# A change to a kernel

A Trainium2 kernel in raw Bass for eight cores. Each change is traced through the code before it is run; then its result is given, and at the end why.

## The reference

~~~python
import jax, jax.numpy as jnp
from jax import lax
import numpy as np
D_MODEL = 2048
BATCH = 8
SEQ = 2048
DEPTH = 1
HEAD_DIM = 128
N_HEADS_SB = 8
N_HEADS_FOX = 8
D_SB = N_HEADS_SB * HEAD_DIM
D_FOX = N_HEADS_FOX * HEAD_DIM
D_FF = -(-8 * D_MODEL // (3 * 256)) * 256
Q_BLOCK = 128
RMS_EPS = 1e-6
SPLIT_SIZES = (D_SB, D_SB, D_SB, D_FOX, D_FOX, D_FOX, N_HEADS_FOX, D_MODEL, D_MODEL)
SPLIT_POINTS = (D_SB, 2 * D_SB, 3 * D_SB,
                3 * D_SB + D_FOX, 3 * D_SB + 2 * D_FOX, 3 * D_SB + 3 * D_FOX,
                3 * D_SB + 3 * D_FOX + N_HEADS_FOX,
                3 * D_SB + 3 * D_FOX + N_HEADS_FOX + D_MODEL)
D_IN = 3 * D_SB + 3 * D_FOX + N_HEADS_FOX + 2 * D_MODEL
kernel_name = "hybrid_stickbreak_forgetting_gated_block"
def rms_norm(x, g):
    xf = x.astype(jnp.float32)
    y = xf * lax.rsqrt(jnp.mean(xf * xf, axis=-1, keepdims=True) + RMS_EPS)
    return (y * g.astype(jnp.float32)).astype(x.dtype)
def split_heads(t, n_heads):
    b, s, _ = t.shape
    return t.reshape(b, s, n_heads, HEAD_DIM).transpose(0, 2, 1, 3)
def merge_heads(t):
    b, h, s, d = t.shape
    return t.transpose(0, 2, 1, 3).reshape(b, s, h * d)
def stick_breaking_block(q_blk, k, v, q_start):
    tq, tk = q_blk.shape[2], k.shape[2]
    z = jnp.einsum("bhqd,bhkd->bhqk", q_blk, k).astype(jnp.float32) * (HEAD_DIM ** -0.5)
    t_idx = q_start + jnp.arange(tq)[:, None]
    s_idx = jnp.arange(tk)[None, :]
    mask = s_idx < t_idx
    log_keep = jnp.where(mask, jax.nn.log_sigmoid(-z), 0.0)
    between = lax.cumsum(log_keep, axis=3, reverse=True) - log_keep
    w = jnp.where(mask, jnp.exp(jax.nn.log_sigmoid(z) + between), 0.0)
    return jnp.einsum("bhqk,bhkd->bhqd", w.astype(v.dtype), v)
def forgetting_block(q_blk, k, v, cum_q, cum_k, q_start):
    tq, tk = q_blk.shape[2], k.shape[2]
    logits = jnp.einsum("bhqd,bhkd->bhqk", q_blk, k).astype(jnp.float32) * (HEAD_DIM ** -0.5)
    logits = logits + cum_q[..., :, None] - cum_k[..., None, :]
    t_idx = q_start + jnp.arange(tq)[:, None]
    s_idx = jnp.arange(tk)[None, :]
    logits = jnp.where(s_idx <= t_idx, logits, -jnp.inf)
    p = jax.nn.softmax(logits, axis=-1)
    return jnp.einsum("bhqk,bhkd->bhqd", p.astype(v.dtype), v)
def token_mixer(u, w_in, b_forget, w_branch_sb, w_branch_fox, w_out):
    s = u.shape[1]
    proj = u @ w_in
    q_sb, k_sb, v_sb, q_fx, k_fx, v_fx, f_logit, g_sb, g_fx = jnp.split(proj, SPLIT_POINTS, axis=-1)
    q_sb, k_sb, v_sb = (split_heads(t, N_HEADS_SB) for t in (q_sb, k_sb, v_sb))
    q_fx, k_fx, v_fx = (split_heads(t, N_HEADS_FOX) for t in (q_fx, k_fx, v_fx))
    log_f = jax.nn.log_sigmoid((f_logit + b_forget).astype(jnp.float32))
    cum = lax.cumsum(log_f.transpose(0, 2, 1), axis=2)
    outs_sb, outs_fx = [], []
    for i in range(s // Q_BLOCK):
        q0, q1 = i * Q_BLOCK, (i + 1) * Q_BLOCK
        outs_sb.append(stick_breaking_block(q_sb[:, :, q0:q1], k_sb[:, :, :q1], v_sb[:, :, :q1], q0))
        outs_fx.append(forgetting_block(q_fx[:, :, q0:q1], k_fx[:, :, :q1], v_fx[:, :, :q1],
                                        cum[:, :, q0:q1], cum[:, :, :q1], q0))
    o_sb = merge_heads(jnp.concatenate(outs_sb, axis=2))
    o_fx = merge_heads(jnp.concatenate(outs_fx, axis=2))
    merged = jax.nn.sigmoid(g_sb) * (o_sb @ w_branch_sb) + jax.nn.sigmoid(g_fx) * (o_fx @ w_branch_fox)
    return merged @ w_out
def swiglu(u, w_gate, w_up, w_down):
    return (jax.nn.silu(u @ w_gate) * (u @ w_up)) @ w_down
def setup_inputs(seed: int = 0) -> dict:
    key = jax.random.key(seed)
    ks = jax.random.split(key, 14)
    f32 = jnp.float32
    def dense(k, fan_in, fan_out):
        return jax.random.normal(k, (DEPTH, fan_in, fan_out), f32) * (fan_in ** -0.5)
    def gain(k):
        return 1.0 + 0.02 * jax.random.normal(k, (DEPTH, D_MODEL), f32)
    return {
        "x": jax.random.normal(ks[0], (BATCH, SEQ, D_MODEL), f32),
        "norm_mix_pre": gain(ks[1]),
        "norm_mix_post": gain(ks[2]),
        "w_in": dense(ks[3], D_MODEL, D_IN),
        "b_forget": 3.0 + 0.1 * jax.random.normal(ks[4], (DEPTH, N_HEADS_FOX), f32),
        "w_branch_sb": dense(ks[5], D_SB, D_MODEL),
        "w_branch_fox": dense(ks[6], D_FOX, D_MODEL),
        "w_out": dense(ks[7], D_MODEL, D_MODEL),
        "norm_ffn_pre": gain(ks[8]),
        "norm_ffn_post": gain(ks[9]),
        "w_ffn_gate": dense(ks[10], D_MODEL, D_FF),
        "w_ffn_up": dense(ks[11], D_MODEL, D_FF),
        "w_ffn_down": dense(ks[12], D_FF, D_MODEL),
    }
def reference(x, norm_mix_pre, norm_mix_post, w_in, b_forget, w_branch_sb, w_branch_fox, w_out,
              norm_ffn_pre, norm_ffn_post, w_ffn_gate, w_ffn_up, w_ffn_down):
    h = x
    for l in range(DEPTH):
        mix = token_mixer(rms_norm(h, norm_mix_pre[l]), w_in[l], b_forget[l],
                          w_branch_sb[l], w_branch_fox[l], w_out[l])
        h = h + rms_norm(mix, norm_mix_post[l])
        ff = swiglu(rms_norm(h, norm_ffn_pre[l]), w_ffn_gate[l], w_ffn_up[l], w_ffn_down[l])
        h = h + rms_norm(ff, norm_ffn_post[l])
    return h
~~~

## The kernel

This version passes the check below. Parts that the changes do not touch are left out, as marked.

~~~python
import numpy as np
import ml_dtypes
from contextlib import ExitStack
import concourse.bass as bass
import concourse.mybir as mybir
from concourse.bass_utils import run_bass_kernel_spmd
F32 = mybir.dt.float32
BF16 = mybir.dt.bfloat16
AF = mybir.ActivationFunctionType
ALU = mybir.AluOpType
D = 2048
S = 2048
NH = 8
DH = 128
DFF = 5632
DIN = 10248
KC = D // 128
FC = DFF // 128
NB = S // 128
NCH = S // 512
EPS = 1e-6
SCALE = DH ** -0.5
COL_F = 6144
COL_GSB = 6152
COL_GFX = 8200
EPOCH = 30000
class Res:
    __slots__ = ("name", "w", "rs")
    def __init__(self, name):
        self.name = name
        self.w = None
        self.rs = {}
class DSem:
    __slots__ = ("sem", "count")
    def __init__(self, sem):
        self.sem = sem
        self.count = 0
class Eng:
    def __init__(self, kb, name):
        self.kb = kb
        self.name = name
        self.sem = kb.new_sem("e_" + name)
        self.own_sems = {self.sem}
        self.count = 0
        self.waited = {}
        self.prog = []
    def wait(self, ev):
        sem, val = ev
        if self.waited.get(sem, 0) >= val:
            return
        self.prog.append(("w", sem, val))
        self.waited[sem] = val
    def tick(self):
        if self.count >= EPOCH:
            self.sem = self.kb.new_sem("e_" + self.name)
            self.own_sems.add(self.sem)
            self.count = 0
        self.count += 1
        return (self.sem, self.count)
# ... lines 60 to 72 left out
class KB:
    def __init__(self, nc, stack):
        self.nc = nc
        self.stack = stack
        self.nsem = 0
        self.pe = Eng(self, "pe")
        self.act = Eng(self, "act")
        self.dve = Eng(self, "dve")
        self.pool = Eng(self, "pool")
        self.sp = Eng(self, "sp")
    def new_sem(self, name):
        self.nsem += 1
        return self.stack.enter_context(self.nc.semaphore(f"{name}_{self.nsem}"))
    def dsem(self, name):
        return DSem(self.new_sem("d_" + name))
    @staticmethod
    def _deps(reads, writes):
        evs = []
        for r in reads:
            if r.w is not None:
                evs.append(r.w)
        for r in writes:
            if r.w is not None:
                evs.append(r.w)
            for s, v in r.rs.items():
                evs.append((s, v))
        return evs
    @staticmethod
    def _commit(ev, reads, writes):
        s, v = ev
        for r in reads:
            if r.rs.get(s, 0) < v:
                r.rs[s] = v
        for r in writes:
            r.w = ev
            r.rs = {}
    def op(self, E, meth, kw, reads=(), writes=()):
        return self.group(E, [(meth, kw)], reads, writes)
    def group(self, E, calls, reads=(), writes=()):
        for ev in self._deps(reads, writes):
            if E is self.pe and ev[0] in E.own_sems:
                continue
            E.wait(ev)
        ev = E.tick()
        E.prog.append(("o", list(calls), ev[0], 1))
        self._commit(ev, reads, writes)
        return ev
    def dma(self, Q, ds, out, in_, reads=(), writes=()):
        return self.dma_multi(Q, ds, [(out, in_)], reads, writes)
    def dma_multi(self, Q, ds, pairs, reads=(), writes=()):
        for ev in self._deps(reads, writes):
            Q.wait(ev)
        Q.prog.append(("o", [("dma_start", dict(out=o, in_=i)) for o, i in pairs], ds.sem, 16))
        ds.count += 16 * len(pairs)
        ev = (ds.sem, ds.count)
        self._commit(ev, reads, writes)
        return ev
class Alloc:
    BASE = 16512
    LIMIT = 16512 + 212736
    def __init__(self, nc):
        self.nc = nc
        self.top = self.BASE
        self.n = 0
        self.live = []
        self.dead = []
    def mark(self):
        return self.top
    def release(self, m):
        keep = []
        for it in self.live:
            (self.dead if it[0] >= m else keep).append(it)
        self.live = keep
        self.top = m
    def kill(self, res):
        keep = []
        for it in self.live:
            (self.dead if it[2] is res else keep).append(it)
        self.live = keep
    def register(self, off, end, res):
        for (o, e, r) in self.dead:
            if o < end and off < e:
                evs = list(r.rs.items())
                if r.w is not None:
                    evs.append(r.w)
                for s_, v in evs:
                    if res.rs.get(s_, 0) < v:
                        res.rs[s_] = v
        self.live.append((off, end, res))
    def alloc(self, name, shape, dtype):
        nbytes = int(np.prod(shape[1:])) * (2 if dtype == BF16 else 4)
        off = (self.top + 63) // 64 * 64
        assert off + nbytes <= self.LIMIT, f"SBUF overflow allocating {name}: {off + nbytes - self.LIMIT} over"
        self.top = off + nbytes
        self.last_off = off
        self.last_end = off + nbytes
        self.n += 1
        return self.nc.alloc_sbuf_tensor_at(f"{name}_{self.n}", shape, dtype, offset=off)
class Filler:
    def __init__(self, items, nticks):
        self.items = list(items)
        self.left = max(1, nticks)
        self.credit = 0.0
    def tick(self, w=1):
        if self.items:
            self.credit += len(self.items) * min(1.0, w / max(1, self.left))
        self.left -= w
        while self.credit >= 1.0 - 1e-9 and self.items:
            self.items.pop(0)()
            self.credit -= 1.0
    def burst(self, k):
        for _ in range(k):
            if self.items:
                self.items.pop(0)()
    def flush(self):
        while self.items:
            self.items.pop(0)()
class Slot:
    def __init__(self, kb, name, shape, dtype, dma=False):
        self.t = kb.al.alloc(name, shape, dtype)
        self.r = Res(name)
        kb.al.register(kb.al.last_off, kb.al.last_end, self.r)
        self.ds = kb.dsem(name) if dma else None
        self.kb = kb
        self.name = name
        self.off = kb.al.last_off
    def view(self, shape, dtype):
        kb = self.kb
        kb.al.n += 1
        return kb.nc.alloc_sbuf_tensor_at(f"{self.name}_v{kb.al.n}", shape, dtype, offset=self.off)
class WStream:
    def __init__(self, kb, stage, q):
        self.kb = kb
# ... lines 206 to 208 left out
        self.far = 1
        self.hold = False
        self.ce = kb.dve
        self.items = []
        self.at = []
        self.turn = 0
        self.nc = 0
        self.nu = 0
    def add(self, src, dst, own=False):
        self.items.append((src, dst, own))
    def queue(self, q):
        self.q = q
        for sl in self.stage:
            sl.ds = self.kb.dsem(sl.name)
    def load(self):
        sl = self.stage[self.turn % len(self.stage)]
        self.turn += 1
        src = self.items[len(self.at)][0]
        self.kb.dma(self.q, sl.ds, sl.t[:, :, :].rearrange("p a b -> p (a b)"),
                    src.rearrange("p a b -> p (a b)"), writes=[sl.r])
        self.at.append(sl)
    def pump(self):
        kb = self.kb
        while self.nc < len(self.items):
            src, dst, own = self.items[self.nc]
            if self.nc >= self.nu + (self.far if own else self.ahead):
                break
            if len(self.at) == self.nc:
                self.load()
            sl = self.at[self.nc]
            kb.op(self.ce, "tensor_copy", dict(out=dst.t[:, :, :].rearrange("p a b -> p (a b)"),
                                              in_=sl.t[:, :, :].rearrange("p a b -> p (a b)")),
                  reads=[sl.r], writes=[dst.r])
            self.nc += 1
        while not self.hold and len(self.at) < min(len(self.items), self.nc + len(self.stage)):
            self.load()
    def use(self):
        dst = self.items[self.nu][1]
        self.nu += 1
        self.pump()
        return dst
def build_nc(debug=None, upto=99):
    nc = bass.Bass("TRN2", target_bir_lowering=False)
    G = {}
    G["wqkv_t"] = nc.dram_tensor("wqkv_t", [48, 128, KC, 128], F32, kind="ExternalInput").ap()
    G["wf_t"] = nc.dram_tensor("wf_t", [128, KC, 8], F32, kind="ExternalInput").ap()
    G["wg_t"] = nc.dram_tensor("wg_t", [32, 128, KC, 128], F32, kind="ExternalInput").ap()
    G["wb_t"] = nc.dram_tensor("wb_t", [KC, 128, 2 * NH, 128], F32, kind="ExternalInput").ap()
    G["wo_t"] = nc.dram_tensor("wo_t", [16, 128, 4, 512], F32, kind="ExternalInput").ap()
    G["wfg_t"] = nc.dram_tensor("wfg_t", [FC, 128, KC, 128], F32, kind="ExternalInput").ap()
    G["wfu_t"] = nc.dram_tensor("wfu_t", [FC, 128, KC, 128], F32, kind="ExternalInput").ap()
    G["wfd_t"] = nc.dram_tensor("wfd_t", [44, 128, 4, 512], F32, kind="ExternalInput").ap()
    G["bf_d"] = nc.dram_tensor("bfg", [128, 128], F32, kind="ExternalInput").ap()
    G["cbf_d"] = nc.dram_tensor("cbf", [128, 3 * 128], BF16, kind="ExternalInput").ap()
    G["cf_d"] = nc.dram_tensor("cf32", [128, 4 * 128 + 1], F32, kind="ExternalInput").ap()
    G["x"] = nc.dram_tensor("x", [S, D], F32, kind="ExternalInput").ap()
    G["grow"] = nc.dram_tensor("grow", [4, 128, D], F32, kind="ExternalInput").ap()
    G["out"] = nc.dram_tensor("out", [S, D], F32, kind="ExternalOutput").ap()
    G["OTs"] = nc.dram_tensor("OTs", [2 * NH, DH, S], BF16).ap()
    G["Ls"] = nc.dram_tensor("Ls", [NH, NB, 128], F32).ap()
    G["mixs"] = nc.dram_tensor("mixs", [S, D], F32).ap()
    G["hs"] = nc.dram_tensor("hs", [S, D], F32).ap()
    G["u2s"] = nc.dram_tensor("u2s", [S, D], BF16).ap()
    G["ffs"] = nc.dram_tensor("ffs", [S, D], F32).ap()
    G["dbg"] = None
    if debug is not None:
        G["dbg"] = {k: nc.dram_tensor("dbg_" + k, shp, dt, kind="ExternalOutput").ap()
                    for k, (shp, dt) in debug.items()}
    with ExitStack() as top:
        arena = top.enter_context(nc.sbuf_tensor("arena", [128, 212736], mybir.dt.uint8))
        kb = KB(nc, top)
        kb.al = Alloc(nc)
        banks = []
        pairs = []
        for i in range(4):
            t = top.enter_context(nc.psum_tensor(f"ps{i}", [128, 1024], F32))
            rs = [Res(f"ps{i}_{j}") for j in range(2)]
            banks += [(t[:, j * 512:(j + 1) * 512], rs[j]) for j in range(2)]
            pairs.append((t, rs))
        _emit(nc, kb, banks, pairs, G, upto)
        with nc.Block() as block:
            @block.sync
            def _(e):
                kb.sp.replay(e)
            @block.tensor
            def _(e):
                kb.pe.replay(e)
            @block.scalar
            def _(e):
                kb.act.replay(e)
            @block.vector
            def _(e):
                kb.dve.replay(e)
            @block.gpsimd
            def _(e):
                kb.pool.replay(e)
    return nc
def _emit(nc, kb, banks, pairs, G, upto):
    PE, ACT, DVE, POOL, SP = kb.pe, kb.act, kb.dve, kb.pool, kb.sp
    al = kb.al
    wqkv_t, wf_t, wg_t, wb_t, wo_t = G["wqkv_t"], G["wf_t"], G["wg_t"], G["wb_t"], G["wo_t"]
    wfg_t, wfu_t, wfd_t = G["wfg_t"], G["wfu_t"], G["wfd_t"]
    bf_d, cbf_d, cf_d, out = G["bf_d"], G["cbf_d"], G["cf_d"], G["out"]
    OTs, mixs, hs, ffs, u2s, dbg = G["OTs"], G["mixs"], G["hs"], G["ffs"], G["u2s"], G["dbg"]
    xn, grow, Ls = G["x"], G["grow"], G["Ls"]
    final_events = []
    cbf = Slot(kb, "cbf", [128, 3 * 128], BF16, dma=True)
    cf = Slot(kb, "cf", [128, 4 * 128 + 1], F32, dma=True)
    bfg = Slot(kb, "bfg", [128, 128], F32, dma=True)
    kb.dma(SP, cbf.ds, cbf.t[:, :], cbf_d, writes=[cbf.r])
    def small_loads():
        kb.dma(SP, bfg.ds, bfg.t[:, :], bf_d, writes=[bfg.r])
        kb.dma(SP, wf32.ds, wf32.t[:, :, :], wf_t, writes=[wf32.r])
    kb.dma(SP, cf.ds, cf.t[:, :], cf_d, writes=[cf.r])
    msb_bf = cbf.t[:, 0:128]
    mfx_bf = cbf.t[:, 128:256]
    ident_bf = cbf.t[:, 256:384]
    tri_f = cf.t[:, 0:128]
    ones_f = cf.t[:, 128:256]
    pre_f = cf.t[:, 256:384]
    eps_f = cf.t[:, 512:513]
    ssum = Slot(kb, "ssum", [128, 64], F32)
    rst = Slot(kb, "rst", [128, 64], F32)
    wf32 = Slot(kb, "wf32", [128, KC, 8], F32, dma=True)
    wfb = Slot(kb, "wfb", [128, KC, 8], BF16)
    zf = Slot(kb, "zf", [128, 128], F32)
    za = Slot(kb, "za", [128, 128], F32)
    cumL = Slot(kb, "cumL", [128, 128], F32, dma=True)
    mx = Slot(kb, "mx", [128, 16], F32)
    wst = [Slot(kb, f"wst{i}", [128, KC, 128], F32, dma=True) for i in range(2)]
    wbf = [Slot(kb, f"wbf{i}", [128, KC, 128], BF16) for i in range(4)]
    mX = al.mark()
    WT0 = Slot(kb, "WT0", [128, 12, 512], BF16)
    Pr = Slot(kb, "Pr", [128, S], BF16)
    assert al.mark() - mX == KC * 128 * 8
    uTh = [Slot(kb, f"uT{i}", [128, KC, S // 2], BF16) for i in range(2)]
    uTr = [Res(f"uT_{i}") for i in range(NB)]
    uTr[0], uTr[8] = uTh[0].r, uTh[1].r
    for i in range(NB):
        if i % 8:
            kb.al.live.append((uTh[i // 8].off, uTh[i // 8].off + KC * S, uTr[i]))
    uTg = [Res(f"uTg_{i}") for i in range(NB)]
    for i in range(NB):
        kb.al.live.append((uTh[i // 8].off, uTh[i // 8].off + KC * S, uTg[i]))
    m_att = al.mark()
    def uTs(k, a, b):
        hf = a // 1024
        return uTh[hf].t[:, k, a - hf * 1024:b - hf * 1024]
    def dump(name, src_ap, src_res, dst_ap=None):
        if dbg is None or name not in dbg:
            return
        ds = kb.dsem("dbg" + name)
        ev = kb.dma(SP, ds, dbg[name] if dst_ap is None else dst_ap, src_ap, reads=[src_res])
        final_events.append(ev)
    def finish():
        for ev in final_events:
            SP.wait(ev)
    def mk_qkv(par):
        q_ = Slot(kb, f"qT{par}", [128, S], BF16)
        k_ = Slot(kb, f"kT{par}", [128, S], BF16)
        v_ = Slot(kb, f"V{par}", [128, NB, 128], BF16)
        return (q_, k_, v_)
    m_q = al.mark()
    al.top = al.LIMIT - 6 * S
# ... lines 373 to 375 left out
    NXS = 5
# ... lines 377 to 386 left out
    def xload(i):
        kb.dma(SP, xs[i % NXS].ds, xs[i % NXS].t[:, :], xn[i * 128:(i + 1) * 128, :], writes=[xs[i % NXS].r])
# ... lines 389 to 417 left out
    bF, rF = banks[4]
    def f_block(blk):
        calls = [("matmul", dict(out=bF[:, blk:128:NB], lhsT=uTs(k, blk * 128, (blk + 1) * 128),
                                 rhs=wfb.t[:, k, :], start=(k == 0), stop=(k == KC - 1))) for k in range(KC)]
        kb.group(PE, calls, reads=[uTr[blk], uTg[blk], wfb.r], writes=[rF])
    evq = []
    clock = {"t": 0, "row": 0, "step": 0, "defer": False}
    def run_evq(bank=None, before=1 << 30):
        for it in list(evq):
            if it[2] < before and (bank is None or it[0] == bank):
                evq.remove(it)
                it[1]()
    def take_bank(i):
        run_evq(bank=i)
        return banks[i]
    def defer(bank, fn):
        if clock["defer"]:
            evq.append((bank, fn, clock["step"]))
        else:
            fn()
    def copy_out(bank, dst, src, sc, wr):
        if clock["defer"]:
            evq.append((bank, lambda: kb.op(ACT, "activation", dict(out=dst, in_=src, func=AF.Copy, scale=sc), writes=wr),
                        clock["step"]))
        else:
            kb.op(DVE, "tensor_scalar", dict(out=dst, in0=src, scalar1=sc, scalar2=None, op0=ALU.mult), writes=wr)
    def at(off, *a, **kw):
        sv = al.top
        al.top = off
        sl = Slot(kb, *a, **kw)
        assert sl.off == off
        al.top = sv
        return sl
# ... lines 451 to 466 left out
        def g1_():
            i_ = cnt["p"] % 2
            bt, br_ = take_bank(i_)
            cnt["p"] += 1
            kb.op(PE, "matmul", dict(out=bt[:, 0:128], lhsT=zf.t[:, :], rhs=tri_f, start=True, stop=True),
                  reads=[zf.r, cf.r], writes=[br_])
            copy_out(i_, za.t[:, :], bt[:, 0:128], 1.0, [br_, za.r])
            gt["i"] = i_
        def g2_():
            run_evq(bank=gt["i"])
            i_ = cnt["p"] % 2
            bt, br_ = take_bank(i_)
            cnt["p"] += 1
            kb.op(PE, "matmul", dict(out=bt[:, 0:128], lhsT=pre_f, rhs=za.t[:, :], start=True, stop=True),
                  reads=[za.r, cf.r], writes=[br_])
            copy_out(i_, mx.t[:, 0:1], bt[:, 127:128], 1.0, [br_, mx.r])
            gt["i"] = i_
        def g3_():
            run_evq(bank=gt["i"])
            kb.op(DVE, "tensor_scalar", dict(out=cumL.t[:, :], in0=za.t[:, :], scalar1=mx.t[:, 0:1], scalar2=None,
                                             op0=ALU.add), reads=[za.r, mx.r], writes=[cumL.r])
            kb.dma(POOL, cumL.ds, Ls.rearrange("h b t -> (h b) t"), cumL.t[:, :], reads=[cumL.r], writes=[L_res])
# ... lines 489 to 491 left out
        qT, kT, V = qkv[par]
        got = {}
        def wsl(j):
            if w3 is not None:
                return w3[j]
            if j not in got:
                got[j] = ws.use()
            return got[j]
# ... lines 500 to 543 left out
        qT, kT, V = qkv[0]
        def qk(i, b, w, dst, sc):
            bt, br_ = banks[b]
            kb.group(PE, [("matmul", dict(out=bt[:, i % 4 * 128:(i % 4 + 1) * 128], lhsT=w.t[:, k, :],
                                          rhs=uTs(k, i * 128, (i + 1) * 128), start=(k == 0), stop=(k == KC - 1)))
                          for k in range(KC)], reads=[w.r, uTr[i], uTg[i]], writes=[br_])
            if i % 4 == 3:
                copy_out(b, dst.t[:, (i - 3) * 128:(i + 1) * 128], bt[:, :], sc, [br_, dst.r])
        def v(i):
            bt, br_ = banks[1]
            kb.group(PE, [("matmul", dict(out=bt[:, i % 4 * 128:(i % 4 + 1) * 128], lhsT=uTs(k, i * 128, (i + 1) * 128),
                                          rhs=w3[2].t[:, k, :], start=(k == 0), stop=(k == KC - 1)))
                          for k in range(KC)], reads=[w3[2].r, uTr[i], uTg[i]], writes=[br_])
            if i % 4 == 3:
                copy_out(1, V.t[:, i - 3:i + 1, :].rearrange("p a b -> p (a b)"), bt[:, :], 1.0, [br_, V.r])
# ... lines 559 to 579 left out
    fi = front_items([ws.use() for _ in range(3)])
    kb.op(POOL, "memset", dict(ap=Pr.t[:, :], constant=1.0), writes=[Pr.r])
    kb.op(DVE, "memset", dict(ap=rs1.t[:, 63:64], constant=1.0), writes=[rs1.r])
    kb.op(ACT, "activation", dict(out=rs1.t[:, 63:64], in_=rs1.t[:, 63:64], func=AF.Exp, scale=-0.5), writes=[rs1.r])
    FSEQ = {1: "K0 F0 K1 F1", 2: "Q0 Q1 K2 F2 Q2", 3: "V0 V1 V2 K3 F3 Q3"}
    todo = []
    for i in range(4, NB):
        todo += [f"{n_}{i}" for n_ in "KFQV"]
    todo = ["V3"] + todo
    front_block(0)
    for i in range(NB):
        if i + 1 < NB:
            front_block(i + 1)
        front_turn(i)
        if i == 0:
            kb.op(DVE, "tensor_copy", dict(out=wfb.t[:, :, :], in_=wf32.t[:, :, :]), reads=[wf32.r], writes=[wfb.r])
        if i == 11:
            ws.hold = False
            ws.pump()
        if i == 14:
            ws.ahead = 1
            ws.pump()
        if i < 4:
            its = FSEQ.get(i, "").split()
        else:
            m_ = todo.index(f"V{i}") + 1 - min(i - 3, 4)
            its = todo[:m_] if i < NB - 1 else list(todo)
            del todo[:len(its)]
        for it in list(its):
# ... lines 609 to 613 left out
    WT = [WT0, WT1]
    WTr = [[WT[e].r] + [Res(f"WT{e}_{r}") for r in range(1, 4)] for e in range(2)]
    for e in range(2):
        for r_ in WTr[e][1:]:
            kb.al.register(WT[e].off, WT[e].off + (12 + 4 * e) * 1024, r_)
    Wr = [Slot(kb, f"W{i}", [128, S], BF16, dma=True) for i in range(4)]
    WrH = [[w_.r, Res(f"W{i}h")] for i, w_ in enumerate(Wr)]
    for i, w_ in enumerate(Wr):
        kb.al.register(w_.off, w_.off + 2 * S, WrH[i][1])
    fx = {"past8": False, "Lhi": Slot(kb, "Lhi", [128, 1024], F32, dma=True),
          "Llo": [Slot(kb, f"Llo{i}", [128, 1024], F32, dma=True) for i in range(2)]}
    m_row = al.mark()
    g0_, gits = gate_items()
    g0_()
    ws.queue(POOL)
    ws.ahead = 2
    ws.pump()
    kp = [Slot(kb, f"kp{i}", [128, S], F32) for i in range(2)]
    def fox_setup():
        al.release(m_row)
        fx["lg"] = [Slot(kb, f"lg{i}", [128, S], F32) for i in range(2)]
    def loadL(h, part):
        if h >= NH:
            return
        sl = fx["Lhi"] if part else fx["Llo"][h % 2]
        src = Ls[h:h + 1, 8 * part:8 * part + 8, :].rearrange("h b t -> h (b t)").broadcast_to([128, 1024])
        kb.dma(POOL, sl.ds, sl.t[:, :], src, reads=[L_res], writes=[sl.r])
    pieces = []
    for hx in range(2 * NH):
        for i in range(NB - 1, -1, -1):
            n = 128 * (i + 1)
            if n > 1024:
                pieces.append((hx, i, 1024, n, False))
                pieces.append((hx, i, 0, 1024, True))
            else:
                pieces.append((hx, i, 0, n, True))
    G_ = len(pieces)
    zp = [pairs[1], pairs[2]]
    pvq = []
    late = []
    LAG = 6500
    def Zp(g):
        hx, i, a, b, last = pieces[g]
        qT, kT, V = qkv[hx % 2]
        t, rs = zp[g % 2]
        calls = []
        for cc in range(a, b, 512):
            e = min(cc + 512, b)
            dg = e == 128 * (i + 1)
            calls.append(("matmul", dict(out=t[:, cc - a:e - a], lhsT=qT.t[:, i * 128:(i + 1) * 128], rhs=kT.t[:, cc:e],
                                         start=True, stop=True)))
            if dg:
                calls.append(("matmul", dict(out=t[:, e - 128 - a:e - a], lhsT=ident_bf, rhs=msb_bf if hx < NH else mfx_bf,
                                             start=False, stop=True, skip_group_check=True)))
        kb.group(PE, calls, reads=[qT.r, kT.r, cbf.r], writes=rs)
    def turn(hx, i, row):
        c, r = divmod(i, 4)
        e = c % 2
        while any(p[2] == e for p in pvq):
            pvq.pop(0)[1]()
        w, ds = Wr[row % 4], Wr[row % 4].ds
        rd, wr = WrH[row % 4], [WTr[e][r]]
        for ev in kb._deps(rd, wr):
            SP.wait(ev)
        SP.prog.append(("o", [("dma_start_transpose", dict(out=WT[e].t[:, 0:i + 1, r * 128:(r + 1) * 128],
                                                           in_=w.t[:, 0:(i + 1) * 128]))], ds.sem, 16))
        ds.count += 16
        kb._commit((ds.sem, ds.count), rd, wr)
        if r == 0:
            st_ = {}
            for b0 in range(0, 4 * c + 4, 8):
                pvq.append((clock["t"] + LAG, lambda b0=b0: PV(hx, c, b0, st_), e, hx))
    def PV(hx, c, b0, st_):
        e = c % 2
        V = qkv[hx % 2][2]
# ... lines 689 to 694 left out
        bO, rO = st_["b"]
        kb.group(PE, [("matmul", dict(out=bO[:, max(0, 128 * (b - 4 * c)):512], lhsT=V.t[:, b, :],
                                      rhs=WT[e].t[:, b, max(0, 128 * (b - 4 * c)):512],
                                      start=(b == 0), stop=(b == 0 or b == n - 1), skip_group_check=True))
                      for b in range(b0, min(b0 + 8, n))], reads=[V.r] + WTr[e], writes=[rO])
        if b0 + 8 >= n:
            ost = st_["o"]
            def ev():
                kb.op(ACT, "activation", dict(out=ost.t[:, :], in_=bO[:, :], func=AF.Copy), writes=[rO, ost.r])
                kb.dma(POOL, ost.ds, OTs[hx, :, c * 512:(c + 1) * 512], ost.t[:, :], reads=[ost.r], writes=[OT_res[hx][c]])
            defer(st_["i"], ev)
    def X_sb(g):
        hx, i, a, b, last = pieces[g]
        t, rs = zp[g % 2]
        row = clock["row"]
        k_, w_, wh = kp[row % 2], Wr[row % 4], WrH[row % 4]
        n = 128 * (i + 1)
        kb.op(ACT, "activation", dict(out=k_.t[:, a:b], in_=t[:, 0:b - a], func=AF.Sigmoid, scale=-1.0),
              writes=rs + [k_.r])
        kb.op(ACT, "activation", dict(out=w_.t[:, a:b], in_=t[:, 0:b - a], func=AF.Sigmoid),
              writes=rs + [wh[1 if a else 0]])
        if last:
            kb.op(DVE, "tensor_tensor_scan", dict(out=Pr.t[:, n - 2::-1], data0=k_.t[:, n - 1:0:-1],
                                                  data1=k_.t[:, n - 1:0:-1], initial=1.0, op0=ALU.mult, op1=ALU.min),
                  reads=[k_.r], writes=[Pr.r])
            kb.op(DVE, "tensor_tensor", dict(out=w_.t[:, 0:n], in0=w_.t[:, 0:n], in1=Pr.t[:, 0:n], op=ALU.mult),
                  reads=[Pr.r], writes=wh)
            turn(hx, i, row)
            clock["row"] += 1
    def X_fox(g):
        hx, i, a, b, last = pieces[g]
        h = hx - NH
        t, rs = zp[g % 2]
        row = clock["row"]
        lg, w_, wh = fx["lg"][row % 2], Wr[row % 4], WrH[row % 4]
        n = 128 * (i + 1)
        p = row % 2
        L = fx["Lhi"] if a else fx["Llo"][h % 2]
        kb.op(DVE, "tensor_tensor", dict(out=lg.t[:, a:b], in0=t[:, 0:b - a], in1=L.t[:, 0:b - a], op=ALU.add),
              reads=[L.r], writes=rs + [lg.r])
        head_end = i == NB - 1
        if late and head_end:
            late.pop(0)()
        if not last:
            return
        nm = mx.t[:, p * 8 + 2:p * 8 + 3]
        kb.op(DVE, "tensor_reduce", dict(out=nm, in_=lg.t[:, 0:n], axis=mybir.AxisListType.X, op=ALU.max, negate=True),
              reads=[lg.r], writes=[mxr[p]])
        den = mx.t[:, p * 8 + 3:p * 8 + 4]
        kb.op(ACT, "activation", dict(out=w_.t[:, 0:n], in_=lg.t[:, 0:n], func=AF.Exp, bias=nm, accum_out=den),
              reads=[lg.r, mxr[p]], writes=wh + [dnr[p]])
        if late:
            late.pop(0)()
        def norm(row=row, den=den, p=p, n=n, w_=w_, wh=wh, hx=hx, i=i):
            rc = mx.t[:, p * 8 + 4:p * 8 + 5]
            kb.op(DVE, "reciprocal", dict(out=rc, in_=den), reads=[dnr[p]], writes=[rcr[p]])
            kb.op(ACT, "activation", dict(out=w_.t[:, 0:n], in_=w_.t[:, 0:n], func=AF.Copy, scale=rc),
                  reads=[rcr[p]], writes=wh)
            turn(hx, i, row)
        late.append(norm)
        clock["row"] += 1
        if i == 8:
            loadL(h + 1, 1)
            fx["past8"] = True
        if h == NH - 1 and i == 7:
            for s_ in fx["lg"]:
                al.kill(s_.r)
            ot_early(range(4, 9))
        if h == NH - 1 and i == 5:
            assert not any(p_[2] == 1 for p_ in pvq)
            for r_ in WTr[1]:
                al.kill(r_)
            ot_early(range(4))
        if i == 0:
            loadL(h + 2, 0)
    mxr = [mx.r, Res("mx1")]
    dnr = [Res(f"dn{i}") for i in range(2)]
    rcr = [Res(f"rc{i}") for i in range(2)]
    def weight(g):
        hx, i, a, b, last = pieces[g]
        return b - a + 300
    sgT = []
    gseq = [(0, 0), (0, 1), (1, 0), (1, 1), (2, 0)]
    OTo = [m_att + 1024 * k_ for k_ in (22, 24, 26, 28, 62, 64, 70, 72, 74, 16, 18, 20, 54, 56, 58, 60)]
    OTt = {}
    def ot_load(h, hf):
        kb.dma(POOL, OTt[h].ds, OTt[h].t[:, :], OTs[h, :, hf * 1024:(hf + 1) * 1024],
               reads=[OT_res[h][2 * hf + i] for i in range(2)], writes=[OTt[h].r])
    def ot_early(hs):
        for h in hs:
            OTt[h] = at(OTo[h], f"OT{h}", [128, 1024], BF16, dma=True)
        for h in hs:
            ot_load(h, 0)
    def pre_gates():
        while any(p[3] < 2 * NH - 1 for p in pvq):
            pvq.pop(0)[1]()
        sv, lim = al.top, al.LIMIT
# ... lines 792 to 801 left out
    def gate_pre_items(gi):
        st_ = {}
        out_ = []
        for tc in range(2):
            for a in range(2):
                def f(tc=tc, a=a):
                    if not sgT:
                        pre_gates()
                    if gi == 4 and len(sgT) == 8:
                        assert fx["past8"]
                        al.kill(fx["Lhi"].r)
                        for i_ in range(2):
                            sgT.append(at(fx["Lhi"].off + 2048 * i_, f"sg{8 + i_}", [128, 512], F32))
                    if tc == 0 and a == 0:
                        st_["w"] = ws.use()
                    w = st_["w"]
# ... lines 818 to 821 left out
                    bt, br_ = st_["b"]
                    kb.group(PE, [("matmul", dict(out=bt[:, :], lhsT=w.t[:, k, :], rhs=uTs(k, tc * 512, (tc + 1) * 512),
                                                  start=(k == 0), stop=(k == KC - 1))) for k in range(8 * a, 8 * a + 8)],
                             reads=[w.r] + uTr[4 * tc:4 * tc + 4] + uTg[4 * tc:4 * tc + 4], writes=[br_])
# ... lines 826 to 831 left out
    tail_items = []
    def new_filler(hx):
        items = []
        if hx + 1 < 2 * NH:
            k_, q_, v_ = proj_items((hx + 1) % 2)
            items = k_ + q_ + v_
        else:
            items = [lambda: None] * 4 + sum([gate_pre_items(gi) for gi in range(len(gseq))], [])
            tail_items.extend(items[-4:])
            items = items[:-4]
        if hx == 0:
            items[16:16] = [gits[2]]
            items[12:12] = [gits[1]]
            items[8:8] = [gits[0]]
        if hx == 2 * NH - 2:
            for n_, (c, j) in enumerate(gseq + [(2, 1)]):
                ws.add(wg_t[c + j * KC], wbf[n_ % 4])
            ws.add(wb_t[0], wbf[2])
            ws.add(wb_t[1], wbf[3])
        return Filler(items, 24 * 300 + 17408)
    filler = new_filler(0)
    filler.burst(1)
    Zp(0)
    Zp(1)
    clock["defer"] = True
    for g in range(G_):
        hx = pieces[g][0]
        clock["step"] = g
        if hx == NH and pieces[g][1] == NB - 1 and pieces[g][2]:
            fox_setup()
        if g == 30:
            loadL(0, 1)
            loadL(0, 0)
            loadL(1, 0)
        if hx < NH:
            X_sb(g)
            run_evq(before=g)
        else:
            run_evq(before=g)
            X_fox(g)
        if g + 2 < G_:
            if pieces[g + 2][0] != pieces[g + 1][0]:
                filler.flush()
                run_evq()
                filler = new_filler(pieces[g + 2][0])
            filler.tick(weight(g + 2))
            Zp(g + 2)
        clock["t"] += weight(g)
        if pvq and pvq[0][0] <= clock["t"]:
            pvq.pop(0)[1]()
    filler.flush()
# ... lines 883 to 889 left out
    run_evq()
    clock["defer"] = False
    al.release(m_att)
    al.LIMIT += 6 * S
    if upto <= 3:
        return finish()
    TH = 1024
    TB = TH // 128
    mix_res = [[Res(f"mix{t}_{n}") for n in range(4)] for t in range(NB)]
    ff_res = [[Res(f"ff{t}_{n}") for n in range(4)] for t in range(NB)]
    h_res = [Res(f"h{t}") for t in range(NB)]
    u2_res = [Res(f"u2{t}") for t in range(NB)]
    nofill = Filler([], 1)
    mK = al.mark()
    for r_ in (WT0.r, Pr.r) + tuple(WTr[0]):
        al.kill(r_)
    al.top = mX
# ... lines 907 to 912 left out
    for hf in range(2):
        for c in range(KC + 2):
            back += [wg_t[c + j * KC] for j in range(2) if c < KC] + ([wb_t[c - 2]] if c >= 2 else [])
        back += [wo_t[i] for i in range(16)]
    for hf in range(2):
        for f in range(FC):
            back += [wfg_t[f], wfu_t[f]]
        back += [wfd_t[i] for i in range(44 if hf == 0 else 33)]
    back.insert(7, back.pop(9))
    for n_, src in enumerate(back):
        if n_ >= 8:
            ws.add(src, ring[(n_ + 2) % 6])
    def rstd_cols(src, dst, c0, c1, fresh):
        kb.op(ACT, "activation", dict(out=dst.t[:, c0:c1], in_=src, func=AF.Ln, scale=1.0 / D, bias=eps_f),
              reads=[cf.r] + fresh, writes=[dst.r])
        kb.op(ACT, "activation", dict(out=dst.t[:, c0:c1], in_=dst.t[:, c0:c1], func=AF.Exp, scale=-0.5),
              writes=[dst.r])
    def load_grow(i):
        g_ = Slot(kb, f"grow{i}", [128, D], F32, dma=True)
        kb.dma(POOL, g_.ds, g_.t[:, :], grow[i], writes=[g_.r])
        return g_
# ... lines 934 to 947 left out
        def tile(c, j, tc):
            return sg[(4 * c + 2 * j + tc) % 12]
        def gate(c, j):
            w = ws.use()
            for tc in range(2):
                bt, br_ = banks[2 * j + tc]
                tsl = (t0 + tc * 512, t0 + (tc + 1) * 512)
                kb.group(PE, [("matmul", dict(out=bt[:, :], lhsT=w.t[:, k, :], rhs=uTs(k, *tsl),
                                              start=(k == 0), stop=(k == KC - 1))) for k in range(KC)],
                         reads=[w.r, uTh[hf].r], writes=[br_])
                s_ = tile(c, j, tc)
                kb.op(ACT, "activation", dict(out=s_.t[:, :], in_=bt[:, :], func=AF.Sigmoid), writes=[br_, s_.r])
# ... lines 960 to 1001 left out
    def evac(hf, tb, n, gt, st, junk, col, dram, res):
        bt, br_ = banks[tb]
        kb.op(DVE, "tensor_tensor", dict(out=st.t[:, :], in0=bt[:, :], in1=gt.t[:, n * 512:(n + 1) * 512], op=ALU.mult),
              reads=[gt.r], writes=[br_, st.r])
        kb.op(ACT, "activation", dict(out=junk.t[:, :], in_=bt[:, :], func=AF.Square,
                                      accum_out=ssum.t[:, col:col + 1]), writes=[br_, junk.r, ssum.r])
        if dram is not None:
            t_ = hf * TB + tb
            kb.dma(POOL, st.ds, dram[t_ * 128:(t_ + 1) * 128, n * 512:(n + 1) * 512], st.t[:, :],
                   reads=[st.r], writes=[res[t_][n]])
    NST = 5
# ... lines 1013 to 1045 left out
            def load():
                kb.dma(POOL, hb.ds, hb.t[:, :], mixs[rows, :], reads=mix_res[t_], writes=[hb.r])
                kb.dma(POOL, xb.ds, xb.t[:, :], xn[rows, :], writes=[xb.r])
            def work():
                kb.op(DVE, "scalar_tensor_tensor", dict(out=hb.t[:, :], in0=hb.t[:, :], scalar=rst.t[:, rcol + tb:rcol + tb + 1],
                                                        in1=xb.t[:, :], op0=ALU.mult, op1=ALU.add),
                      reads=[rst.r, xb.r], writes=[hb.r])
                kb.op(ACT, "activation", dict(out=ub[:, :], in_=hb.t[:, :], func=AF.Square, accum_out=st1.t[:, 0:1]),
                      reads=[hb.r], writes=[xb.r, st1.r])
                kb.dma(POOL, hb.ds, hs[rows, :], hb.t[:, :], reads=[hb.r], writes=[h_res[t_]])
                rstd_cols(st1.t[:, 0:1], st1, 1, 2, [])
                kb.op(DVE, "scalar_tensor_tensor", dict(out=ub[:, :], in0=hb.t[:, :], scalar=st1.t[:, 1:2],
                                                        in1=g2.t[:, :], op0=ALU.mult, op1=ALU.mult),
                      reads=[hb.r, st1.r, g2.r], writes=[xb.r])
                kb.dma(POOL, us, u2s[rows, :], ub[:, :], reads=[xb.r], writes=[u2_res[t_]])
# ... lines 1061 to 1065 left out
    def load_u2T(hf, tb, u2T, u2Tr):
        t_ = hf * TB + tb
        for ev in kb._deps([u2_res[t_]], [u2Tr[tb]]):
            SP.wait(ev)
        ds = tsem[tb]
        SP.prog.append(("o", [("dma_start_transpose", dict(out=u2T.t[:, :, tb * 128:(tb + 1) * 128],
                                                           in_=u2s[t_ * 128:(t_ + 1) * 128, :]))], ds.sem, 16))
        ds.count += 16
        kb._commit((ds.sem, ds.count), [u2_res[t_]], [u2Tr[tb]])
# ... lines 1075 to 1101 left out
        def mk(tb):
            t_ = hf * TB + tb
            rows = slice(t_ * 128, (t_ + 1) * 128)
            def load():
                kb.dma(POOL, fb.ds, fb.t[:, :], ffs[rows, :], reads=ff_res[t_], writes=[fb.r])
                kb.dma(POOL, hb.ds, hb.t[:, :], hs[rows, :], reads=[h_res[t_]], writes=[hb.r])
            def work():
                kb.op(DVE, "scalar_tensor_tensor", dict(out=fb.t[:, :], in0=fb.t[:, :], scalar=rst.t[:, rcol + tb:rcol + tb + 1],
                                                        in1=hb.t[:, :], op0=ALU.mult, op1=ALU.add),
                      reads=[rst.r, hb.r], writes=[fb.r])
                final_events.append(kb.dma(POOL, fb.ds, out[rows, :], fb.t[:, :], reads=[fb.r]))
            return [load, work]
# ... lines 1114 to 1116 left out
    def nomid(n, g):
        return None
# ... lines 1119 to 1143 left out
    def mid1(n, g):
        if 4 * n + g in turns:
            load_u2T(0, turns.index(4 * n + g), u2T, u2Tr)
# ... lines 1147 to 1159 left out
    def mid2(n, g):
        if n >= 1 and g in (2, 5, 8):
            k = (n - 1) * 3 + g // 3
            if k < TB:
                load_u2T(1, k, u2T, u2Tr)
# ... lines 1165 to 1176 left out
    for i in range(11):
        ws.add(wfd_t[33 + i], wl[i], True)
    def mid3(n, g):
        if n == 2:
            ws.far = 4 + g
# ... lines 1182 to 1195 left out
    def lastload(tb):
        t_ = TB + tb
        rows = slice(t_ * 128, (t_ + 1) * 128)
        f_, h_ = fb[tb % 3], hb[tb % 3]
        kb.dma(POOL, h_.ds, h_.t[:, :], hs[rows, :], reads=[h_res[t_]], writes=[h_.r])
        kb.dma(POOL, f_.ds, f_.t[:, 0:1536], ffs[rows, 0:1536], reads=ff_res[t_][0:3], writes=fq[tb % 3])
    lastload(0)
    lastload(1)
    for tb in range(TB):
# ... lines 1205 to 1209 left out
        bt, br_ = banks[tb]
        kb.group(PE, [("matmul", dict(out=bt[:, :], lhsT=aT.t[:, f, tb * 128:(tb + 1) * 128],
                                      rhs=wls[f // 4].t[:, :, :].rearrange("p a b -> p (a b)")[:, (f % 4) * 512:(f % 4 + 1) * 512],
                                      start=(f == 0), stop=(f == FC - 1))) for f in range(FC)],
                 reads=Ar + [w_.r for w_ in wls], writes=[br_])
        kb.op(ACT, "activation", dict(out=junk.t[:, :], in_=bt[:, :], func=AF.Square,
                                      accum_out=ssum.t[:, tb * 4 + 3:tb * 4 + 4]), writes=[br_, junk.r, ssum.r])
        kb.op(DVE, "tensor_tensor", dict(out=f_.t[:, 1536:2048], in0=bt[:, :], in1=gf.t[:, 1536:2048], op=ALU.mult),
              reads=[gf.r], writes=[br_, fq[tb % 3][1]])
        kb.op(DVE, "tensor_reduce", dict(out=rst.t[:, 48:49], in_=ssum.t[:, tb * 4:tb * 4 + 4],
                                         axis=mybir.AxisListType.X, op=ALU.add), reads=[ssum.r], writes=[rst.r])
        rstd_cols(rst.t[:, 48:49], rst, 49, 50, [])
        for q in range(2):
            qs = slice(q * 1024, (q + 1) * 1024)
            kb.op(DVE, "scalar_tensor_tensor", dict(out=f_.t[:, qs], in0=f_.t[:, qs], scalar=rst.t[:, 49:50],
                                                    in1=h_.t[:, qs], op0=ALU.mult, op1=ALU.add),
                  reads=[rst.r, h_.r], writes=[fq[tb % 3][q]])
            final_events.append(kb.dma(ACT if q else SP, fds[tb % 3 + 3 * q], out[rows, qs], f_.t[:, qs],
                                       reads=[fq[tb % 3][q]]))
    finish()
def _consts():
    j = np.arange(128)[:, None]
    s = np.arange(128)[None, :]
    cb = np.concatenate([
        np.where(s >= j, -1e30, 0.0),
        np.where(s > j, -1e30, 0.0),
        np.eye(128),
    ], axis=1).astype(ml_dtypes.bfloat16)
    before = (j // NB == s // NB) & (j % NB < s % NB)
    cfm = np.concatenate([(j <= s).astype(np.float32), np.ones((128, 128), np.float32),
                          before.astype(np.float32), np.eye(128, dtype=np.float32),
                          np.full((128, 1), EPS, np.float32)], axis=1)
    return np.ascontiguousarray(cb), np.ascontiguousarray(cfm)
def make_in_maps(inputs, cores):
    cb, cfm = _consts()
    g = np.stack([np.asarray(inputs[k], np.float32)[0] for k in
                  ("norm_mix_pre", "norm_mix_post", "norm_ffn_pre", "norm_ffn_post")])
    bfg = np.ascontiguousarray(np.broadcast_to(
        np.repeat(np.asarray(inputs["b_forget"], np.float32)[0], NB)[None, :], (128, 128)))
    def tiles(w):
        w = np.asarray(w, np.float32)
        K_, N_ = w.shape
        return np.ascontiguousarray(w.reshape(K_ // 128, 128, N_ // 128, 128).transpose(2, 1, 0, 3))
    def wide(w):
        w = np.asarray(w, np.float32)
        K_, N_ = w.shape
        t = w.reshape(K_ // 512, 4, 128, N_ // 512, 512).transpose(3, 0, 2, 1, 4)
        return np.ascontiguousarray(t.reshape(-1, 128, 4, 512))
# ... lines 1258 to 1260 left out
    shared = {
# ... lines 1262 to 1269 left out
        "grow": np.ascontiguousarray(np.broadcast_to(g[0:4, None, :], (4, 128, D))),
        "bfg": bfg, "cbf": cb, "cf32": cfm,
    }
    x = np.asarray(inputs["x"], np.float32)
# ... lines 1274 to 1279 left out
def kernel(**inputs):
    nc = build_nc()
    in_maps = make_in_maps(inputs, list(range(8)))
    res = run_bass_kernel_spmd(nc, in_maps, core_ids=list(range(8)))
    out = np.stack([np.asarray(r["out"], np.float32) for r in res.results])
    return out
~~~

## The check

Each version is built for the chip and then run in the instruction-level simulator with its race detector on. The run must end, and the outputs must be finite and agree with the reference within bounds. A version can fail by a data race, a semaphore race, a deadlock, NaN or inf, wrong values, a read of memory that it has not written, or a refusal by the build. The simulator fills memory that was never written with NaN and refuses most reads of bytes that still belong to an earlier tile. The race detector takes semaphore waits and drains, with what follows from them, as order. Queue order serves between TensorE's matmuls and transposes, except in the row-tile case below; on another engine it does not order a compute instruction's write after an earlier compute instruction's read, whatever the distance. It also counts as data races, when nothing orders them, two engines on one PSUM bank and 32-partition quadrant, reads included; two matmuls from different row tiles of one tiling mode into one bank and quadrant; and two Pool instructions in which different Q7 cores both read or both write the same 16 partitions, the cores being counted from each operand's start partition. A wait on an engine's compute instruction covers its earlier compute instructions. Most reads of SBUF or PSUM bytes last written under another tensor's name are refused, padding included.

## Change 1, to the kernel above

~~~diff
--- before.py
+++ after.py
@@ -259,7 +259,7 @@
     G["wfu_t"] = nc.dram_tensor("wfu_t", [FC, 128, KC, 128], F32, kind="ExternalInput").ap()
     G["wfd_t"] = nc.dram_tensor("wfd_t", [44, 128, 4, 512], F32, kind="ExternalInput").ap()
     G["bf_d"] = nc.dram_tensor("bfg", [128, 128], F32, kind="ExternalInput").ap()
-    G["cbf_d"] = nc.dram_tensor("cbf", [128, 3 * 128], BF16, kind="ExternalInput").ap()
+    G["cbf_d"] = nc.dram_tensor("cbf", [128, 4 * 128], BF16, kind="ExternalInput").ap()
     G["cf_d"] = nc.dram_tensor("cf32", [128, 4 * 128 + 1], F32, kind="ExternalInput").ap()
     G["x"] = nc.dram_tensor("x", [S, D], F32, kind="ExternalInput").ap()
     G["grow"] = nc.dram_tensor("grow", [4, 128, D], F32, kind="ExternalInput").ap()
@@ -312,7 +312,7 @@
     OTs, mixs, hs, ffs, u2s, dbg = G["OTs"], G["mixs"], G["hs"], G["ffs"], G["u2s"], G["dbg"]
     xn, grow, Ls = G["x"], G["grow"], G["Ls"]
     final_events = []
-    cbf = Slot(kb, "cbf", [128, 3 * 128], BF16, dma=True)
+    cbf = Slot(kb, "cbf", [128, 4 * 128], BF16, dma=True)
     cf = Slot(kb, "cf", [128, 4 * 128 + 1], F32, dma=True)
     bfg = Slot(kb, "bfg", [128, 128], F32, dma=True)
     kb.dma(SP, cbf.ds, cbf.t[:, :], cbf_d, writes=[cbf.r])
@@ -320,7 +320,8 @@
         kb.dma(SP, bfg.ds, bfg.t[:, :], bf_d, writes=[bfg.r])
         kb.dma(SP, wf32.ds, wf32.t[:, :, :], wf_t, writes=[wf32.r])
     kb.dma(SP, cf.ds, cf.t[:, :], cf_d, writes=[cf.r])
-    msb_bf = cbf.t[:, 0:128]
+    low_bf = cbf.t[:, 0:128]
+    upp_bf = cbf.t[:, 384:512]
     mfx_bf = cbf.t[:, 128:256]
     ident_bf = cbf.t[:, 256:384]
     tri_f = cf.t[:, 0:128]
@@ -629,9 +630,16 @@
     ws.ahead = 2
     ws.pump()
     kp = [Slot(kb, f"kp{i}", [128, S], F32) for i in range(2)]
+    Um, Umr = fx["Llo"][1].view([128, S], BF16), fx["Llo"][1].r
+    kb.op(POOL, "memset", dict(ap=Um[:, 0:S - 128], constant=0.0), writes=[Umr])
+    kb.op(POOL, "tensor_copy", dict(out=Um[:, S - 128:S], in_=upp_bf), reads=[cbf.r], writes=[Umr])
     def fox_setup():
         al.release(m_row)
         fx["lg"] = [Slot(kb, f"lg{i}", [128, S], F32) for i in range(2)]
+    def mask_next(h, i):
+        L = fx["Lhi"] if i >= 8 else fx["Llo"][h % 2]
+        blk = L.t[:, (i % 8) * 128:(i % 8 + 1) * 128]
+        kb.op(POOL, "tensor_tensor", dict(out=blk, in0=blk, in1=mfx_bf, op=ALU.add), reads=[cbf.r], writes=[L.r])
     def loadL(h, part):
         if h >= NH:
             return
@@ -659,13 +667,9 @@
         calls = []
         for cc in range(a, b, 512):
             e = min(cc + 512, b)
-            dg = e == 128 * (i + 1)
             calls.append(("matmul", dict(out=t[:, cc - a:e - a], lhsT=qT.t[:, i * 128:(i + 1) * 128], rhs=kT.t[:, cc:e],
                                          start=True, stop=True)))
-            if dg:
-                calls.append(("matmul", dict(out=t[:, e - 128 - a:e - a], lhsT=ident_bf, rhs=msb_bf if hx < NH else mfx_bf,
-                                             start=False, stop=True, skip_group_check=True)))
-        kb.group(PE, calls, reads=[qT.r, kT.r, cbf.r], writes=rs)
+        kb.group(PE, calls, reads=[qT.r, kT.r], writes=rs)
     def turn(hx, i, row):
         c, r = divmod(i, 4)
         e = c % 2
@@ -713,10 +717,13 @@
               writes=rs + [k_.r])
         kb.op(ACT, "activation", dict(out=w_.t[:, a:b], in_=t[:, 0:b - a], func=AF.Sigmoid),
               writes=rs + [wh[1 if a else 0]])
+        if b == n:
+            kb.op(POOL, "tensor_tensor", dict(out=w_.t[:, n - 128:n], in0=w_.t[:, n - 128:n], in1=low_bf, op=ALU.mult),
+                  reads=[cbf.r], writes=[wh[1 if a else 0]])
         if last:
             kb.op(DVE, "tensor_tensor_scan", dict(out=Pr.t[:, n - 2::-1], data0=k_.t[:, n - 1:0:-1],
-                                                  data1=k_.t[:, n - 1:0:-1], initial=1.0, op0=ALU.mult, op1=ALU.min),
-                  reads=[k_.r], writes=[Pr.r])
+                                                  data1=Um[:, S - 1:S - n:-1], initial=1.0, op0=ALU.mult, op1=ALU.max),
+                  reads=[k_.r, Umr], writes=[Pr.r])
             kb.op(DVE, "tensor_tensor", dict(out=w_.t[:, 0:n], in0=w_.t[:, 0:n], in1=Pr.t[:, 0:n], op=ALU.mult),
                   reads=[Pr.r], writes=wh)
             turn(hx, i, row)
@@ -732,6 +739,11 @@
         L = fx["Lhi"] if a else fx["Llo"][h % 2]
         kb.op(DVE, "tensor_tensor", dict(out=lg.t[:, a:b], in0=t[:, 0:b - a], in1=L.t[:, 0:b - a], op=ALU.add),
               reads=[L.r], writes=rs + [lg.r])
+        if a or (last and i <= 8):
+            if i:
+                mask_next(h, i - 1)
+            elif h + 1 < NH:
+                mask_next(h + 1, NB - 1)
         head_end = i == NB - 1
         if late and head_end:
             late.pop(0)()
@@ -859,10 +871,11 @@
         clock["step"] = g
         if hx == NH and pieces[g][1] == NB - 1 and pieces[g][2]:
             fox_setup()
+            mask_next(0, NB - 1)
+            loadL(1, 0)
         if g == 30:
             loadL(0, 1)
             loadL(0, 0)
-            loadL(1, 0)
         if hx < NH:
             X_sb(g)
             run_evq(before=g)
@@ -1231,9 +1244,10 @@
     j = np.arange(128)[:, None]
     s = np.arange(128)[None, :]
     cb = np.concatenate([
-        np.where(s >= j, -1e30, 0.0),
+        np.where(s < j, 1.0, 0.0),
         np.where(s > j, -1e30, 0.0),
         np.eye(128),
+        np.where(s < j, 0.0, 1.0),
     ], axis=1).astype(ml_dtypes.bfloat16)
     before = (j // NB == s // NB) & (j % NB < s % NB)
     cfm = np.concatenate([(j <= s).astype(np.float32), np.ones((128, 128), np.float32),
~~~

### Trace

1. The hunks in order.
 - `cbf_d` and slot `cbf` grow from 384 to 512 bf16 columns, 768 to 1024 bytes per partition.
 - `msb_bf` gives way to `low_bf` (columns 0:128) and `upp_bf` (384:512).
 - `Um` is a bf16 [128, 2048] view on `Llo[1]`, filled by POOL. `mask_next` adds `mfx_bf` into one 128-column block of `Lhi` or `Llo`.
 - `Zp` loses the identity-times-mask matmuls and its read of `cbf.r`.
 - `X_sb` gains a POOL multiply of the diagonal block of `w_`. The scan takes `Um` as data1, and max replaces min.
 - `X_fox` gains calls of `mask_next`.
 - The main loop calls `mask_next(0, 15)` and `loadL(1, 0)` at the fox start; the latter leaves g == 30.
 - `_consts` gets four bf16 blocks.

2. Constants. `_consts` concatenates four 128-wide blocks, so `cb` is [128, 512], and the DMA fills all of `cbf.t[:, :]`. Block 0 is 1 where s < j. Block 3 is 1 where s >= j. Blocks 1 and 2 keep their places for `mfx_bf` and `ident_bf`. The DMA writes `cbf.r`, and each new reader lists `cbf.r`.

3. Space. The growth is 256 bytes per partition, a multiple of 64, so later offsets shift evenly. The assertion `al.mark() - mX == KC * 128 * 8` is relative. Several phases allocate in lines left out, so their totals cannot be formed.

4. Does `Um` clash with `Llo[1]`? `Um` is 2048*2 = 4096 bytes and `Llo[1]` is 1024*4 = 4096, at the same offset. Both use the resource `fx["Llo"][1].r`. The memset covers columns 0:1920 and the copy 1920:2048, both under `Um`'s name. The copy waits for the memset through `Umr.w`, because `group` skips own-engine events only for PE. No load of `Llo[1]` precedes the fox start now: g == 30 loads only `Lhi` and `Llo[0]`. The later `loadL(1, 0)` writes `sl.r`, so it waits for the last scan in `Umr.rs` and rewrites all 4096 bytes under `Llo[1]`'s own name. The alias is clean.

5. Scan lengths. With n = 2048, `Pr.t[:, 2046::-1]`, `k_.t[:, 2047:0:-1]` and `Um[:, 2047:0:-1]` each have 2047 elements. With n = 1152: Pr has 1151, k runs 1151..1, and `Um[:, 2047:896:-1]` has 1151. With n = 128, each has 127. Element m of k meets Um column S-n+m, so the diagonal block meets the last 128 columns.

6. Scan values. For a masked s >= j, the state is max(state*k, 1) = 1 because k is at most 1. For s < j, it is max(state*k, 0) = state*k. That is the product over unmasked keys, as wanted. `Pr[n-1]` is not rewritten by the row's scan; at n = 1920 it holds a finite value from the previous row. Column s = 127 of the diagonal block has s >= j for every j, so `low_bf` makes w zero there and the product is zero. Both scan inputs lie in SBUF at partition 0.

7. POOL multiply on `w_`. For n = 1152 the piece (1024, 1152) has b == n, touches columns 1024:1152 and uses `wh[1]`. For n = 1024 the piece (0, 1024) touches 896:1024 and uses `wh[0]`. For n = 128 it is columns 0:128 and `wh[0]`. The multiply is a write of the resource that ACT's second sigmoid just wrote, so it waits for ACT. The DVE product writes all of `wh`, so it waits for POOL. All operands are in SBUF, starting at partition 0, so each Q7 core keeps its own partitions. The stick-breaking half holds.

8. `Zp`. Each 512-column chunk is now one matmul with `start=True, stop=True`, and every column read by X is written. `rs` still orders it against the readers. The lost read of `cbf.r` goes with the lost operands.

9. Deadlock? New waits point only to events emitted earlier, because `_deps` reads committed events. POOL's queue, which also issues weight loads, may be delayed, but no cycle can form among the printed operations.

10. Fox masks, first trips, h = 0. Before g's X_fox with i = 15, `mask_next(0, 15)` masks Lhi block 7 (keys 1920..2047). It is ordered after the `loadL(0, 1)` DMA through `L.r`. Piece (15, 1024, 2048) has a = 1024: DVE reads Lhi, then `if a or (...)` calls `mask_next(0, 14)`, Lhi block 6. The POOL add waits for the DVE read in `L.r.rs`. Piece (15, 0, 1024) reads `Llo[0]`, still unmasked, and does not trigger because i = 15 > 8. Row 14 reads only `L.t[:, 0:896]`, blocks 8..14, with block 14 masked. This is correct.

11. Middle trips. i = 9: piece (1024, 1280) reads Lhi blocks 8 and 9, then `mask_next(h, 8)` masks Lhi block 0. The other piece (0, 1024) reads the unmasked Llo. Correct.

12. i = 8, the crossing from Lhi to Llo. n = 1152 > 1024, so `pieces` holds (8, 1024, 1152, False) and then (8, 0, 1024, True). On the first, a = 1024 is true, so `mask_next(h, 7)` runs. There 7 < 8 selects `fx["Llo"][h % 2]`, columns 896:1024, and adds -1e30 where s > j. Is block 7 of Llo still needed unmasked? The second piece of the same row computes `lg.t[:, 0:1024] = t + L.t[:, 0:1024]` from that Llo. The dependency on `L.r` makes DVE wait for the POOL add, so the masked data is read on every schedule. Keys 896..1023 are all in the past for queries 1024..1151, yet key 896+s is removed for query 1024+j whenever s > j. Then `last and i <= 8` calls `mask_next(h, 7)` a second time, giving -2e30, which does no further harm. This happens for all eight fox heads.

13. Size of the error. For j = 0, keys 897..1023 vanish: the 127 nearest predecessors. The forget bias is about 3, so log_f is typically a few hundredths below zero per token and weight concentrates on recent keys. Queries just after 1024 lose most of their softmax mass. The softmax renormalises over the diagonal and far keys, so values stay finite but are plainly different in those rows. The error passes through `w_branch_fox`, `w_out` and the norm at order of the signal, not at rounding size.

14. Remaining trips. i = 7: piece (0, 1024) is last, reads Llo with block 7 masked, then masks block 6. That is right. i = 0 calls `mask_next(h + 1, 15)` on Lhi, which `loadL(h + 1, 1)` refilled at i = 8; the add waits for that DMA. Then `loadL(h + 2, 0)` refills Llo after row 0 has read it. For h = 7, `h + 1 < NH` stops the call. No NaN arises: -1e30 and -2e30 are finite in fp32, and each row keeps its own diagonal key.

15. Weighing. Aliasing, scan, POOL ordering and matmul removal hold. The single certain fault is the premature mask at i = 8 in every fox head, fully ordered and so not a race. The run is expected to end with finite outputs that are wrong in rows 1024 onward of the row-8 block, by more than bf16 noise. Wrong values are forecast.

Verdict before the run: it gives wrong values (chance of passing: 5 in 100).

### Result

The version gave wrong values.

~~~text
output 0 (8, 2048, 2048): relative error 3.605e-02 (under 2e-2 is asked for); farthest at (3, 1024, 1173): 0.20049065351486206 for -4.8343400955200195
~~~

## Trying a fix

Step 12 of the trace found this fault: the condition masks block 7 of `Llo` at row 8's first piece. The farthest element, (3, 1024, 1173), lies at query 1024, the j = 0 of step 13, and 3.605e-02 exceeds 2e-2. A repair must mask only after the second piece reads.

~~~diff
--- before.py
+++ after.py
@@ -740,5 +740,5 @@
         kb.op(DVE, "tensor_tensor", dict(out=lg.t[:, a:b], in0=t[:, 0:b - a], in1=L.t[:, 0:b - a], op=ALU.add),
               reads=[L.r], writes=rs + [lg.r])
-        if a or (last and i <= 8):
+        if (a and i > 8) or (last and i <= 8):
             if i:
                 mask_next(h, i - 1)
~~~

Row 8 now calls `mask_next(h, 7)` once, after its second piece has read `Llo`; the POOL add waits for that read, and row 7 waits for the add. Rows above 8 still mask from the `Lhi` piece and rows below from their only piece, so each next diagonal is masked once. Space is unchanged, and one POOL operation per head goes. A smaller numerical fault could have been hidden, but the step-by-step values elsewhere hold, so a pass is likely. Chance of passing: 94 in 100.

The patched version passed the check.

The pass confirms that the early mask at i = 8 was the only fault that the check could see; the patched version was not run on a chip. The patch cures it: the call for block 7 now comes once per fox head, after the piece (8, 0, 1024) has read `Llo`. It adds no wait, keeps the whole change, and gives up only the early call at row 8's first piece; the call after the second piece stays. The printed code shows no other place to mend.

## Why change 1 failed

The rule comes from the code: a block of a shared bias buffer may be masked for the next row only after the present row's last read of it. Before the change the mask went onto the diagonal block of the scores in PSUM, never into `L`.

A chip would be harmed too: the operations are ordered by semaphores and compute the same wrong softmax (not run).

The trace in hindsight. Step 12 decided it. Recounted and matching: the 127 lost keys of step 13, the scan lengths 2047, 1151 and 127 of step 5, the 4096 bytes of both views in step 4, and the -2e30 after the second addition. The deciding steps 10, 11, 12 and 14 hold. Step 3's "later offsets shift evenly" is too broad: what is allocated after `al.top = al.LIMIT - 6 * S` is placed from the fixed limit and does not shift.

Step 3 left the space total open because allocations are left out, and the size of the error in step 13 was an estimate; the first run settled that it exceeds the bound. The pass of the patched version, with only this condition changed, settles in the simulator the doubts over the space, the `Um` alias, the scan, the POOL multiply and deadlock. No second fault showed.

To carry over. When a mask moves from per-tile scores into a shared bias buffer edited in place, list each row's pieces at the point where the row crosses from one buffer to the other, and check that the edit for the next row comes after the present row's last read of that buffer.
